# A change to a kernel

A Trainium2 kernel in raw Bass. Each change is traced through the code before it is run; then its result is given, and at the end why.

## The inputs

From the reference program:

~~~python
D_MODEL = 1024
BATCH = 1
SEQ = 128
DEPTH = 2
DEC_BATCH = 1
DEC_SEQ = 256
PAST_LEN = 128
GRID_W = 64
N_AB = (DEPTH + 1) // 2
N_C = DEPTH // 2
EPS = 1e-6
RW_HEADS = 8
RW_HEAD = 64
RW_DIM = RW_HEADS * RW_HEAD
W_LORA = 64
A_LORA = 64
G_LORA = 128
LNX_EPS = 64e-5
RW_IN = 3 * RW_DIM + W_LORA + A_LORA + G_LORA
RW_SPLITS = (RW_DIM, 2 * RW_DIM, 3 * RW_DIM, 3 * RW_DIM + W_LORA, 3 * RW_DIM + W_LORA + A_LORA)
MLA_HEADS = 4
QK_NOPE = 128
QK_ROPE = 64
QK_HEAD = QK_NOPE + QK_ROPE
V_HEAD = 128
Q_LORA = 256
KV_LORA = 128
MLA_DIM = MLA_HEADS * V_HEAD
MLA_IN = Q_LORA + KV_LORA + QK_ROPE
AB_IN = RW_IN + MLA_IN
ROPE_THETA = 10000.0
Q_BLOCK = 128
HY_SHORT = 3
HY_BANDS = 16
HY_EMB = 1 + 2 * HY_BANDS
HY_HIDDEN = 64
HY_TARGET = 1e-2
HY_FAST = 0.3
HY_SLOW = 1.5
PEER_KEYS = 128
PEER_N = PEER_KEYS * PEER_KEYS
PEER_HEADS = 8
PEER_DKEY = 256
PEER_TOPK = 16
TOKEN_BLOCK = 128
kernel_name = 'rwkv7_mla_hyena_peer_prefix_diffusion_step'
~~~

The reference program's inputs, by name, type and shape:

~~~text
x_prompt: float32 [1, 128, 1024]
x_sample: float32 [1, 256, 1024]
state_rwkv_fwd: float32 [1, 1, 8, 64, 64]
state_rwkv_bwd: float32 [1, 1, 8, 64, 64]
cache_mla_ckv: float32 [1, 1, 128, 128]
cache_mla_kpe: float32 [1, 1, 128, 64]
c: float32 [1, 1024]
c_ctx: float32 [1024]
norm_g: float32 [2, 2, 1024]
w_mod: float32 [2, 1024, 6144]
b_mod: float32 [2, 6144]
ab_w_in: float32 [1, 1024, 2240]
rw_mu: float32 [1, 1792]
rw_w0: float32 [1, 2, 512]
rw_w2: float32 [1, 2, 64, 512]
rw_a0: float32 [1, 2, 512]
rw_a2: float32 [1, 2, 64, 512]
rw_g2: float32 [1, 128, 512]
rw_k_k: float32 [1, 512]
rw_k_a: float32 [1, 512]
rw_r_k: float32 [1, 8, 64]
rw_lnx_g: float32 [1, 512]
rw_lnx_b: float32 [1, 512]
mla_q_norm: float32 [1, 256]
mla_q_up: float32 [1, 256, 768]
mla_kv_norm: float32 [1, 128]
mla_kv_up: float32 [1, 128, 1024]
mla_qn: float32 [1, 192]
mla_kn: float32 [1, 192]
ab_w_out: float32 [1, 1024, 1024]
hy_w_in: float32 [1, 1024, 3072]
hy_b_in: float32 [1, 3072]
hy_conv_w: float32 [1, 3, 3072]
hy_conv_b: float32 [1, 3072]
hy_f_w1: float32 [1, 33, 64]
hy_f_b1: float32 [1, 64]
hy_f_w2: float32 [1, 64, 64]
hy_f_b2: float32 [1, 64]
hy_f_w3: float32 [1, 64, 2048]
hy_f_freq: float32 [1, 64]
hy_bias: float32 [1, 1024]
hy_w_out: float32 [1, 1024, 1024]
peer_w_q: float32 [2, 1024, 2048]
peer_keys: float32 [2, 8, 2, 128, 128]
peer_u: float32 [2, 16384, 1024]
peer_v: float32 [2, 16384, 1024]
~~~

## The kernel

This version passes the check below. Parts that the changes do not touch are left out, as marked.

~~~python
from contextlib import ExitStack
from itertools import zip_longest
import numpy as np
import concourse.bass as bass
from concourse import mybir
F32 = mybir.dt.float32
U32 = mybir.dt.uint32
BF16 = mybir.dt.bfloat16
F32R = mybir.dt.float32r
ALU = mybir.AluOpType
ACT = mybir.ActivationFunctionType
AX = mybir.AxisListType
P = 128
D = 1024
KD = D // P
TILES = 3
T = TILES * P
# ... lines 18 to 20 left out
PAIRS = HEADS // 2
CH = 64
NCH = T // CH
MLA_HEADS = 4
QK = 192
KEYTILES = 4
SLOT = 4096
RING = 3
TOPK = 16
SIDES = 16
SLICE = 16
# ... lines 32 to 34 left out
BLOCKS = SLICE // STEPS
BUILD = 8
# ... lines 37 to 43 stand in the diff
JOB = {}
# ... lines 45 to 51 stand in the diff
for _j in range(N_JOBS):
    _uv = [_j - JOB[("uv", _l)] for _l in range(2) if 0 <= _j - JOB[("uv", _l)] < UVJOBS]
    _slot = _uv[0] % UVRING if _uv else _j % RING
    _same = [_i for _i in range(_j) if SLOT_OF[_i] == _slot]
    SLOT_OF.append(_slot)
# ... lines 57 to 66 stand in the diff
          ("norm1b", 6, 1), ("wk1", 28, 1), ("sel1", 1, 3), ("hot1", 6, 1), ("gate1b", (6, 7, 14, 15), 1)]
def plan_banks():
    used, first, groups = [0] * 8, {}, {}
    for stage, gs, n in STAGES:
        first[stage], groups[stage] = list(used), range(gs) if isinstance(gs, int) else gs
        for q in groups[stage]:
            used[q % 8] += n
    return first, groups
FIRST, GROUPS = plan_banks()
def use_of(stage, q, i=0):
    same = [g for g in GROUPS[stage] if g % 8 == q % 8]
    before = FIRST[stage][q % 8] + same.index(q)
# ... lines 79 to 90 left out
for _name, _n in [("mu", 14), ("k_k", 4), ("k_a", 4), ("r_k", 4), ("w0", 8), ("a0", 8), ("g", 32), ("b_mod", 96),
                  ("b_in", 24), ("conv_w", 72), ("conv_b", 24), ("bias", 8), ("f_b1", 1), ("f_b2", 1), ("freq", 1),
                  ("cond", 16)]:
# ... lines 94 to 97 left out
def build(nc, io):
    with ExitStack() as ctx:
        def sb(name, shape, dt=F32):
            return ctx.enter_context(nc.sbuf_tensor(name, shape, dt))
        sems = {}
        def s(name):
            if name not in sems:
                sems[name] = ctx.enter_context(nc.semaphore(name))
            return sems[name]
        ring = sb("ring", [P, RING, SLOT])
        x = sb("x", [P, TILES, D])
        cols = sb("cols", [P, N_COLS])
        modc = sb("modc", [P, 2, 48, 2])
        gsc = sb("gsc", [P, KD, 2])
        condT = sb("condT", [P, KD, 2])
        ident = sb("ident", [P, P])
        stacked = sb("stacked", [P, CH])
        iota = sb("iota", [P, P])
        rep16 = sb("rep16", [P, P * BUILD], BF16)
        ones = sb("ones", [P, P])
        headones = sb("headones", [P, P])
        stat = sb("stat", [P, 64])
        elast = sb("elast", [P, 2, PAIRS, NCH])
        coef = sb("coef", [P, PAIRS, NCH])
        shared = sb("shared", [P, 4480])
        masks = shared[:, 0:2048].rearrange("p (m c) -> p m c", m=16)
        ST = shared[:, 2048:3072].rearrange("p (s d m v) -> p s d m v", s=2, d=2, m=PAIRS)
        s0 = shared[0:64, 3072:4096].rearrange("v (d h k) -> v d h k", d=2, h=HEADS)
        scanmask = shared[:, 4096:4480]
# ... lines 127 to 130 left out
        with nc.sbuf_tensor("arena", [P, 27648], F32) as arena, nc.sbuf_tensor("hT", [P, KD, T], F32) as hT:
            pass
        wd = sb("wd", [P, 2, T, SLICE])
        xs = sb("xs", [P, 2, KD, T], F32R)
        us = sb("us", [P, 2, 2, D], F32R)
        vs = sb("vs", [P, 2, 2, D], F32R)
        gs = sb("gs", [P, 2, 2, T], F32R)
        ohA = sb("ohA", [P, 2, P, BUILD], BF16)
        ohE = sb("ohE", [P, SLICE, BUILD], BF16)
        ohB = sb("ohB", [P, 2, 3, SLICE, BUILD], BF16)
        psum = ctx.enter_context(nc.psum_tensor("psum", [P, 8, 512], F32))
        def area(off, *shape):
            n = 1
            for d in shape:
                n *= d
            assert off + n <= 27648, (off, shape)
            a = arena[:, off:off + n]
            if len(shape) == 1:
                return a
            names = "abcd"[:len(shape)]
            return a.rearrange("p (%s) -> p %s" % (" ".join(names), " ".join(names)),
                               **{names[k]: shape[k] for k in range(len(shape) - 1)})
        rkv = area(0, 12, T)
# ... lines 154 to 162 left out
        q = area(mla0 + 4160, 3, MLA_HEADS, QK)
        kx = area(mla0 + 6464, KEYTILES, MLA_HEADS, QK)
        vx = area(mla0 + 9536, KEYTILES, MLA_HEADS, P)
        qTn = area(mla0 + 11584, MLA_HEADS, T)
        qTr = area(mla0 + 13120, MLA_HEADS, T)
        kTn = area(mla0 + 14656, MLA_HEADS, 4 * P)
        kTr = area(mla0 + 16704, MLA_HEADS, 4 * P)
# ... lines 170 to 172 left out
        rows = area(mla0 + 18752, N_ROWS)
        rope = area(mla0 + 19520, 2, 2, 32)
        rtmp = area(mla0 + 19648, 4, 2, MLA_HEADS, 32)
        assert mla0 + 19648 + 1024 <= 27648
        tilde = area(5376, 8, PAIRS, T)
        gateT = area(17664, PAIRS, T)
        kk = area(19200, PAIRS, T)
        ld = area(20736, PAIRS, T)
        cum = area(22272, PAIRS, T)
        cumx = area(23808, PAIRS, T)
# ... lines 183 to 185 left out
        assert [SLOT_OF[j] for j in SCRATCH] == [0, 1]
        def transients(base, sa):
            m = [base[:, 2560 + 512 * n:3072 + 512 * n] for n in range(10)]
            return [base[:, 0:2560].rearrange("p (n m c) -> p n m c", n=5, m=PAIRS)] + m + [
                base[:, 7680:7936], base[:, 7936:8192], sa]
# ... lines 191 to 197 stand in the diff
        ysq = area(tr0 + 2048, NCH, PAIRS, CH)
        zexp = area(tr0 + 3584, 2, PAIRS, P)
        vtok = area(tr0 + 4608, NCH, PAIRS, CH)
# ... lines 201 to 230 left out
        lo = area(17024, HEADS, TOPK)
        oh = area(17152, HEADS, TOPK, TOPK)
# ... lines 233 to 238 stand in the diff
        def landed(eng, job):
            eng.wait_ge(s("landed%d" % SLOT_OF[job]), 16 * LANDING[job])
        def bank_free(eng, stage, g, i=0):
            u = use_of(stage, g, i)
            if not (isinstance(u, int) and u == 0):
                eng.wait_ge(s("bank_free%d" % (g % 8)), u)
            return psum[:, g % 8, :]
        def bank_full(eng, stage, g, i=0):
            eng.wait_ge(s("bank_full%d" % (g % 8)), use_of(stage, g, i) + 1)
            return psum[:, g % 8, :]
        def full(ins, g):
            ins.then_inc(s("bank_full%d" % (g % 8)), 1)
        def copied(eng, stage, g, i=0):
            eng.wait_ge(s("bank_free%d" % (g % 8)), use_of(stage, g, i) + 1)
        def free(ins, g):
            ins.then_inc(s("bank_free%d" % (g % 8)), 1)
# ... lines 255 to 265 left out
        def tell(eng, ins, name, value):
            ins.then_inc(s(name), 1)
            eng.wait_ge(s(name), value)
# ... lines 269 to 303 left out
        def _(sp):
            for ap, src in [(x[:, 0, :], io["x_prompt"][0]),
# ... lines 306 to 309 left out
                sp.dma_start(ap, src).then_inc(s("inputs"), 16)
            def job_load(j, k, used):
                if used is not None:
                    sp.wait_ge(s("slot_used"), used)
# ... lines 314 to 325 left out
            for l in range(2):
                first = JOB[("uv", l)]
# ... lines 328 to 333 left out
        def _(pool):
            bank_full(pool, "norm0", 5)
            for ap, src in [(masks, io["masks"]), (rows, io["rows"].to_broadcast([P, N_ROWS])),
# ... lines 337 to 341 left out
                pool.dma_start(ap, src).then_inc(s("mixer_params"), 16)
# ... lines 343 to 361 left out
            pool.wait_ge(s("scan_done"), 1)
# ... lines 363 to 371 left out
        def _(pe):
# ... lines 373 to 381 stand in the diff
                    for k in range(KD):
                        ins = mm(b[0:2, :], condT[:, k, :], w[:, k, :], start=k == 0, stop=k == KD - 1)
                        if k == 0 and job > 0:
                            hand_back(ins)
                    full(ins, n)
                def columns(n):
# ... lines 388 to 395 stand in the diff
                    if n > 0:
                        columns(n - 1)
                columns(3)
            def norm_transposes(stage):
                for t in range(TILES):
                    pe.wait_ge(s("normed"), NORM_NO[stage] * TILES + t + 1)
                    for h in range(2):
                        b = bank_free(pe, stage, 2 * t + h)
                        for k in range(4):
                            ins = nc.tensor.transpose(b[:, k * P:(k + 1) * P],
                                                      (xn, xn2)[t % 2][:, (4 * h + k) * P:(4 * h + k + 1) * P], ident[:])
                            if stage != "norm1" and t == 0 and h == 0 and k == 0:
                                hand_back(ins)
                        full(ins, 2 * t + h)
# ... lines 410 to 423 left out
            def out_product(l):
                for j in range(2):
                    job = JOB[("out", l)] + j
                    landed(pe, job)
                    w = slot(job).rearrange("p (k n) -> p k n", k=KD)
                    for t in range(TILES):
                        token_product("out%d" % l, 3 * j + t, w, 512, t, back=j == 1 and t == 0)
            def gate_rows(stage, l):
                pe.wait_ge(s("gate_cols"), GATE_NO[stage] + 1)
                for c in range(2):
                    for h in range(2):
                        g = GROUPS[stage][2 * c + h]
                        b = bank_free(pe, stage, g)
                        for k in range(4):
                            ins = mm(b[:, k * P:(k + 1) * P], gate_bc[:, 8 * c + 4 * h + k, :], ident[:],
                                     start=True, stop=True)
                            if (c, h, k) == (0, 0, 0) and (stage[-1] == "b" or stage == "gate1"):
                                hand_back(ins)
# ... lines 442 to 449 stand in the diff
            for j in range(4):
                job = JOB[("in", 0)] + j
                landed(pe, job)
                w = slot(job).rearrange("p (k n) -> p k n", k=KD)
                for m in range(4 if j < 3 else 2):
                    feature_product("in0", 4 * j + m, w, slice(m * P, (m + 1) * P), back=j > 0 and m == 0)
            job = JOB[("in", 0)] + 4
            landed(pe, job)
            for t in range(TILES):
                token_product("in0", 14 + t, slot(job).rearrange("p (k n) -> p k n", k=KD), 448, t, back=t == 0)
            small = slot(JOB[("small", 0)])
            q_up = small[:, 0:1536].rearrange("p (k n) -> p k n", k=2)
            kv_up = small[:, 1536:2560]
            w2a2 = small[:, 2560:3584].rearrange("p (d n) -> p d n", d=2)
            g2 = small[:, 3584:4096]
# ... lines 465 to 502 left out
            for h in range(MLA_HEADS):
# ... lines 504 to 506 left out
                for t in range(TILES):
                    keys = slice(0, P) if t == 0 else slice(P, 4 * P)
# ... lines 509 to 535 left out
            for d in range(2):
                for part in range(2):
                    for m in range(PAIRS):
                        g = 8 * d + 4 * part + m
                        b = bank_free(pe, "lora", g)
                        full(mm(b[:, 0:T], w2a2[:, d, m * P:(m + 1) * P], lora_rhs[:, part, :],
                                start=True, stop=True), g)
            for m in range(PAIRS):
                b = bank_free(pe, "lora", 16 + m)
                full(mm(b[:, 0:T], g2[:, m * P:(m + 1) * P], gd, start=True, stop=True), 16 + m)
            pe.wait_ge(s("mixer_params"), 16 * 8)
            for d in range(2):
                for h in range(2):
                    b = bank_free(pe, "state_in", 2 * d + h)
                    for n in range(2):
                        m = 2 * h + n
# ... lines 552 to 567 stand in the diff
                S = ST[:, 0 if stage == "scanp" else 1, d]
                def pairs(g, lhsT, rhs, n=P):
                    b = bank_free(pe, stage, sg(d, g), i)
                    for m in range(PAIRS):
                        ins = mm(b[:, m * n:(m + 1) * n], lhsT(m), rhs(m), start=True, stop=True)
                    full(ins, sg(d, g))
# ... lines 574 to 634 left out
                for m in range(PAIRS):
                    o = b[:, m * CH:(m + 1) * CH]
                    mm(o, ktok[:, m * P:(m + 1) * P], Vt[:, m * CH:(m + 1) * CH], start=True, stop=False)
                    ins = mm(o, btok[:, m * P:(m + 1) * P], SA[:, m * CH:(m + 1) * CH], start=False, stop=True)
                full(ins, sg(d, 25))
# ... lines 640 to 643 left out
            for d in range(2):
                pe.wait_ge(s("state_ready%d" % d), 3)
                b = bank_free(pe, "state_out", d)
                for m in range(PAIRS):
                    ins = nc.tensor.transpose(b[0:64, m * P:(m + 1) * P], ST[:, 0, d, m, :], ident[:])
# ... lines 649 to 660 stand in the diff
            gate_rows("gate0", 0)
            for g in range(NCH, 2 * NCH):
                copied(pe, "yT", g)
            copied(pe, "att", 5, MLA_HEADS - 1)
            out_product(0)
            def peer(l):
# ... lines 667 to 670 left out
                for j in range(4):
                    job = JOB[("wq", l)] + j
                    landed(pe, job)
                    w = slot(job).rearrange("p (k n) -> p k n", k=KD)
                    for m in range(4):
                        feature_product("wk%d" % l, WQ[4 * j + m], w, slice(m * P, (m + 1) * P), back=m == 0)
                        if m == 0 and j > 0:
                            key_products(l, j - 1)
# ... lines 679 to 685 stand in the diff
                        ins = nc.tensor.transpose(b[:, n * P:(n + 1) * P], pick[:, n, :], ident[:])
                        if n == 0 and t == (TILES - 1, 0)[l]:
                            hand_back(ins)
                    full(ins, SELG[l])
# ... lines 690 to 704 left out
            def hot(l):
# ... lines 706 to 715 left out
                def products(out, a, b, start, stop, used=False):
                    for n, (ka, kb) in enumerate(((0, 0), (0, 1), (1, 0))):
                        ins = mm(out, a[ka], b[kb], start=start and n == 0, stop=stop and n == 2,
                                 skip_group_check=True)
                        if used and n == 0:
                            ins.then_inc(s("slot_used"), 1)
# ... lines 722 to 781 left out
            for j in range(6):
                job = JOB[("in", 1)] + j
# ... lines 784 to 860 left out
        def _(dve):
# ... lines 862 to 865 left out
            def rms(ss, n, count, eps=EPS):
                a = stat[:, ss:ss + n]
                V.tensor_scalar(a, a, 1.0 / count, eps, ALU.mult, ALU.add).then_inc(s("to_root"), 1)
# ... lines 869 to 891 left out
            def add_out(stage, gate, order):
                for n in (1, 3):
                    copied(dve, gate, GROUPS[gate][n])
                for g, t, h in order:
# ... lines 896 to 902 left out
                    ins = V.tensor_tensor(xs, xs, tmp, ALU.add)
                    if g == 5:
                        x_new[0] += 1
                        tell(dve, ins, "x_new", x_new[0])
# ... lines 907 to 909 left out
            L(V.memset(ones[:], 1.0))
            dve.wait_ge(s("cond_sig"), 1)
            cond = cols[:, COLS["cond"]:COLS["cond"] + 16].rearrange("p (k c) -> p k c", k=KD)
# ... lines 913 to 919 stand in the diff
            mu = cols[:, COLS["mu"]:COLS["mu"] + 14]
            L(V.tensor_scalar(stat[:, 32:46], mu, 0.5, None, ALU.mult))
            L(V.tensor_scalar(stat[:, 46:60], mu, -1.0, 1.0, ALU.mult, ALU.add))
            for g in range(14):
                dst = rkv[:, g, :] if g < 12 else (wdad, gd)[g - 12]
                pd = pad[:, g % 2, :]
                dve.wait_ge(s("bank_free%d" % (g % 8)), use_of("in0", g) + 1)
                L(V.tensor_tensor(padt[:, 1:386], pd[:, 0:385], pd[:, 2:387], ALU.add))
                L(V.tensor_scalar(padt[:, 1:386], padt[:, 1:386], stat[:, 32 + g:33 + g], None, ALU.mult))
                om = stat[:, 46 + g:47 + g]
                L(V.scalar_tensor_tensor(dst[:, 0:P], pd[:, 1:129], om, padt[:, 1:129], ALU.mult, ALU.add))
                tell(dve, V.scalar_tensor_tensor(dst[:, P:T], pd[:, 130:386], om, padt[:, 130:386], ALU.mult, ALU.add),
# ... lines 932 to 1012 left out
            for d in range(2):
                for m in range(PAIRS):
                    copied(dve, "lora", 8 * d + m)
                    copied(dve, "lora", 8 * d + 4 + m)
                L(V.tensor_scalar(ld, ld, decay, None, ALU.mult))
                for m in range(PAIRS):
                    L(V.tensor_tensor_scan(cum[:, m, :], scanmask, ld[:, m, :], 0.0, ALU.mult, ALU.add))
                tell(dve, V.tensor_tensor(cumx, cum, ld, ALU.subtract), "cums", d + 1)
                dve.wait_ge(s("decays"), d + 1)
                tr, ta, tb, tk = (tilde[:, 4 * d + n] for n in range(4))
                L(V.tensor_tensor(tr, tr, rkv[:, 0:4, :], ALU.mult))
# ... lines 1024 to 1027 left out
                for m in range(PAIRS):
                    L(V.tensor_scalar(lr[:, m, :], lr[:, m, :], -1.0, col("k_a", m), ALU.add, ALU.mult))
                kd = cum
                L(V.scalar_tensor_tensor(kd, lr, 1.0, rkv[:, 4:8, :], ALU.add, ALU.mult))
                L(V.tensor_tensor(tk, tk, kd, ALU.mult))
                if d == 0:
                    tell(dve, V.tensor_copy(gateT, kd), "dir_done", 1)
# ... lines 1035 to 1041 stand in the diff
                    L(ins)
            tell(dve, ins, "gate_free", 1)
            L(V.memset(ST[:, 0], 0.0))
            for g in range(4):
                d, h = g // 2, g % 2
                b = bank_full(dve, "state_in", g)
                free(V.tensor_copy(ST[:, 1, d, 2 * h:2 * h + 2, :], b[:, 0:2 * CH].rearrange("p (m c) -> p m c", m=2)), g)
                copied(dve, "state_in", g)
# ... lines 1050 to 1064 stand in the diff
                c = chunk
                def expand(n):
                    src = tilde[:, 4 * d + n]
                    L(V.tensor_copy(ex[0:64, n, :, 0:CH], src[0:64, :, bass.ts(c, CH)]))
                    V.tensor_copy(ex[64:P, n, :, CH:P], src[64:P, :, bass.ts(c, CH)]).then_inc(s("expanded%d" % d), 1)
# ... lines 1070 to 1086 left out
                V.tensor_tensor(blocks(TT), blocks(TT), eye, ALU.add).then_inc(s("t_ready%d" % d), 1)
# ... lines 1088 to 1092 left out
                for lev in range(1, 6):
# ... lines 1094 to 1103 left out
                    V.tensor_copy(stat[:, 62:63], ones[:, 0:1]).then_inc(s("t_ready%d" % d), 1)
# ... lines 1105 to 1117 left out
                else:
                    ins = V.tensor_copy(stat[:, 61:62], ones[:, 0:1])
# ... lines 1120 to 1125 left out
            with dve.Fori(0, 4) as i:
                back = dve.snap(5 - i)
                enter(i * per + (c0 + 2 * per))
# ... lines 1129 to 1134 stand in the diff
            n = NCH * PAIRS
            mean, var = stat[:, 0:n], stat[:, n:2 * n]
            L(V.tensor_reduce(mean, yr, AX.X, ALU.add))
# ... lines 1138 to 1140 left out
            L(V.tensor_reduce(var, ysr, AX.X, ALU.add))
            rms(n, n, CH, LNX_EPS)
            L(V.tensor_tensor(ycr, ycr, bc(var, CH), ALU.mult))
# ... lines 1144 to 1156 stand in the diff
                free(V.tensor_tensor(vtok[:, c], b[:, 0:256].rearrange("p (m v) -> p m v", m=PAIRS), cf, ALU.mult), c)
# ... lines 1158 to 1169 stand in the diff
                norm("norm%db" % l, l, 1)
                for g, t in [(g, t) for g in range(4) for t in range(TILES)]:
# ... lines 1172 to 1239 left out
                def dense(g, tok, par):
                    dve.wait_ge(s("w_ready"), g + 1)
                    V.tensor_reduce(wd[:, par, bass.ds(tok, BUILD), :], psum[:, 7, 0:3 * SLICE * BUILD].rearrange(
                        "p (t m n) -> p t n m", t=BUILD, m=3), AX.X, ALU.add).then_inc(s("w_copied"), 1)
                def step(lin, sl, j, u, par, where):
# ... lines 1245 to 1248 left out
                    if build:
                        first = sl(SLICE * BUILD, SLICE * BUILD)
# ... lines 1251 to 1310 left out
            V.tensor_copy(stat[:, 62:63], ones[:, 0:1]).then_inc(s("slot_used"), 1)
            dve.wait_ge(s("slot_used"), JOB[("in", 1)] + 6)
# ... lines 1313 to 1377 left out
            V.tensor_copy(stat[:, 62:63], ones[:, 0:1]).then_inc(s("y_done"), 1)
        @block.scalar
        def _(act):
# ... lines 1381 to 1387 left out
            def norm(stage, l, part):
# ... lines 1389 to 1395 left out
                tell(act, ins, "x_squares", no + 1)
                root(0, 3)
                act.wait_ge(s("gsc_ready"), no + 1)
                for t in range(TILES):
                    c = 0 if t == 0 else 1
                    for h in range(2):
                        b = bank_full(act, stage, 2 * t + h)
                        for j in range(4):
                            k = 4 * h + j
# ... lines 1405 to 1420 stand in the diff
                    row(n)
                    if n > 0:
                        columns(n - 1)
                columns(3)
            def gate_rows(stage):
                for c in range(2):
                    for h in range(2):
                        g = GROUPS[stage][2 * c + h]
                        b = bank_full(act, stage, g)
                        free(A(gate_row[:, c, 512 * h:512 * h + 512], b, ACT.Copy), g)
# ... lines 1431 to 1440 stand in the diff
                if g >= 2:
                    act.wait_ge(s("shifted"), g - 1)
                b = bank_full(act, "in0", g)
                L(A(pad[:, g % 2, 1:129], b[:, 0:P], ACT.Copy))
                free(A(pad[:, g % 2, 130:386], b[:, P:T], ACT.Copy), g)
            for t in range(TILES):
                b = bank_full(act, "in0", 14 + t)
                free(A(mla[:, t, :], b[:, 0:448], ACT.Copy), 14 + t)
# ... lines 1449 to 1476 left out
            for h in range(MLA_HEADS):
                if h > 0:
                    bank_full(act, "att", 4, h - 1)
                for t, (o, n) in enumerate(((0, 1), (1, 3), (4, 3))):
# ... lines 1481 to 1487 left out
                    A(stat[:, 60:61], ones[:, 0:1], ACT.Copy).then_inc(s("exps"), 1)
# ... lines 1489 to 1495 left out
            A(lora_rhs[64:P, 1, :], wdad[64:P, :], ACT.Copy).then_inc(s("lora_in"), 1)
# ... lines 1497 to 1500 left out
            for d in range(2):
                if d == 0:
                    act.wait_ge(s("kk_ready"), 1)
                else:
                    act.wait_ge(s("dir_done"), 1)
                for part, (dst, name) in enumerate(((ld, "w0"), (lr, "a0"))):
                    for m in range(PAIRS):
                        g = 8 * d + 4 * part + m
                        b = bank_full(act, "lora", g)
# ... lines 1510 to 1515 left out
                for n, (dst, src, sign) in enumerate((((tr, cum, 1.0), (ta, cumx, 1.0), (tb, cum, -1.0)),
                                                      ((tr, cumx, -1.0), (ta, cum, -1.0), (tb, cumx, 1.0)))[d]):
                    ins = A(dst, src, ACT.Exp, scale=sign)
# ... lines 1519 to 1524 stand in the diff
                free(A(gateT[:, m, :], b[:, 0:T], ACT.Copy), 16 + m)
            def scan_item(stage, i, d, base, chunk):
                ex, NT, NTm, Tm, TT, Pm, KT, RkT, RbT, ktok, btok, Vt, Xt, SA = scan_mem[d]
                for n, src in ((3, tilde[:, 4 * d + 3]), (4, rkv[:, 8:12, :])):
                    L(A(ex[0:64, n, :, 0:CH], src[0:64, :, bass.ts(chunk, CH)], ACT.Copy))
                    A(ex[64:P, n, :, CH:P], src[64:P, :, bass.ts(chunk, CH)], ACT.Copy).then_inc(s("expanded%d" % d), 1)
                yield
                for g, dst in ((1, NT), (5, ktok), (6, btok), (7, Vt)):
                    b = bank_full(act, stage, sg(d, g), i)
                    free(A(dst, b[:, 0:dst.shape[1]], ACT.Copy), sg(d, g))
                g = 8
                for lev in range(1, 6):
                    yield
                    b = bank_full(act, stage, sg(d, g), i)
                    free(A(Pm, b, ACT.Copy), sg(d, g))
# ... lines 1540 to 1551 left out
            for d in range(2):
                b = bank_full(act, "state_out", d)
                free(A(s0[:, d].rearrange("v h k -> v (h k)"), b[0:64, :], ACT.Copy), d)
                copied(act, "state_out", d)
                A(stat[:, 60:61], ones[:, 0:1], ACT.Copy).then_inc(s("state_copied"), 1)
                act.wait_ge(s("state_copied"), d + 1)
            with act.Fori(0, 4) as i:
                back = act.snap(5 - i)
# ... lines 1560 to 1566 stand in the diff
                landed(act, JOB[("keys", l)])
                A(subkeys.rearrange("p a n -> p (a n)"), slot(JOB[("keys", l)])[:, 0:2048],
                  ACT.Copy).then_inc(s("subkeys_in"), 1)
                def scores(g):
                    for t in range(TILES):
                        b = bank_full(act, "wk%d" % l, KEYG[t][g])
                        free(A(sc[:, 4 * g:4 * g + 4, t, :], blocks(b), ACT.Copy), KEYG[t][g])
                for g in range(16):
                    b = bank_full(act, "wk%d" % l, WQ[g])
                    free(A(qT[:, g, :], b[:, 0:T], ACT.Copy), WQ[g])
                    if g > 0 and g % 4 == 0:
                        scores(g // 4 - 1)
# ... lines 1579 to 1585 stand in the diff
                    free(A(sel[:, 0:3, t * P:(t + 1) * P], b[:, 0:384].rearrange("p (n c) -> p n c", n=3), ACT.Copy),
                         SELG[l])
                j0 = JOB[("uv", l)]
                c0 = P * l
                A(xs[:, 0], hT[:], ACT.Copy).then_inc(s("x_hi"), 1)
                def u_part(u):
                    A(us[:, u % 2, 0, :], table(j0, u)[0], ACT.Copy).then_inc(s("u_hi"), 1)
                def step(lin, sl, j, u, par, where):
                    n = lin(STEPS, c0 + u)
                    if where != "end":
                        if u % 2 == 1:
                            job = j0 + (u + 1) // 2
                            act.wait_ge(s("landed%d" % SLOT_OF[job]), lin(16, 16 * LANDING[job]))
# ... lines 1599 to 1601 left out
                    A(vs[:, u % 2, 0, :], table(j0, u)[1], ACT.Copy).then_inc(s("v_hi"), 1)
                    act.wait_ge(s("h_ready"), n + 1)
                    at_least(act, "g_made", n - 1)
                    A(gel[:, u % 2, :], psum[:, 6, 0:T], ACT.Gelu_apprx_tanh).then_inc(s("gelu_done"), 1)
                    act.wait_ge(s("g_made"), n + 1)
                    A(gs[:, u % 2, 0, :], gw[:, u % 2, :], ACT.Copy).then_inc(s("g_hi"), 1)
                landed(act, j0)
                u_part(0)
                def first_dense(g, tok, par):
                    act.wait_ge(s("w_ready"), g + 1)
                    A(wd[:, 0, bass.ds(tok, BUILD), :], psum[:, 6 + par, 0:SLICE * BUILD].rearrange(
                        "p (t n) -> p t n", t=BUILD), ACT.Copy).then_inc(s("w_copied"), 1)
# ... lines 1614 to 1649 left out
def weight_jobs(w):
    n = -(-w.shape[1] // 512)
    out = np.zeros((n, P, KD, 512), np.float32)
    for j in range(n):
        part = w[:, 512 * j:512 * (j + 1)]
        out[j, :, :, :part.shape[1]] = part.reshape(KD, P, -1).transpose(1, 0, 2)
    return out.reshape(n, P, SLOT)
# ... lines 1657 to 1686 left out
    for L, o in ((P, 0), (2 * P, P)):
# ... lines 1688 to 1694 left out
def scan_masks():
    j, t = np.arange(P)[:, None] % CH, np.arange(P)[None, :] % CH
    out = []
    for d in range(2):
        for lev in range(6):
# ... lines 1700 to 1703 left out
            out.append(m)
    out += [j < t, j <= t, j > t, j >= t]
    return np.stack(out, 1).astype(np.float32)
def fill(n):
    return np.zeros((P, n), np.float32)
def kernel(**inputs):
# ... lines 1710 to 1712 left out
    f = np.float32
    zpos, window = hyena_constants()
# ... lines 1715 to 1721 stand in the diff
            small[:, 0:1536] = a["mla_q_up"][0].reshape(2, P, 768).transpose(1, 0, 2).reshape(P, 1536)
            small[:, 1536:2560] = a["mla_kv_up"][0]
# ... lines 1724 to 1730 stand in the diff
            win[:, 0:3072] = window.reshape(P, 3072)
            flt[0:64, 0:2048] = a["hy_f_w3"][0]
# ... lines 1733 to 1741 left out
            jobs += [win[None], flt[None], dft[None], weight_jobs(a["hy_w_out"][0])]
        keys = fill(SLOT)
        keys[:, 0:2048] = a["peer_keys"][l].reshape(SIDES, P, P).transpose(2, 0, 1).reshape(P, 2048)
# ... lines 1745 to 1800 left out
~~~

## The check

Each version is built for the chip and then run in the instruction-level simulator with its race detector on. The run must end, and the outputs must be finite and agree with the reference within bounds. A version can fail by a data race, a semaphore race, a deadlock, NaN or inf, wrong values, a read of memory that it has not written, or a refusal by the build. The simulator fills memory that was never written with NaN and refuses most reads of bytes that still belong to an earlier tile.

## Change 1, to the kernel above

~~~diff
--- before.py
+++ after.py
@@ -37,7 +37,8 @@
 PER_STEP = T // BUILD // SLICE
 NG = T // BUILD
 UVJOBS = 64
-JOB_COUNTS = [[("mod", 12), ("in", 5), ("small", 1), ("scratch", 2), ("out", 2), ("keys", 1), ("wq", 4), ("mod1", 12),
+JOB_COUNTS = [[("mod", 4), ("in", 5), ("small", 1), ("mod0b", 8), ("scratch", 2), ("out", 2), ("keys", 1), ("wq", 4),
+               ("mod1", 12),
                ("uv", UVJOBS)],
               [("in", 6), ("window", 1), ("filter", 1), ("dft", 1), ("out", 2), ("keys", 1),
                ("wq", 4), ("uv", UVJOBS)]]
@@ -45,7 +46,7 @@
 N_JOBS = 0
 for _l, _jobs in enumerate(JOB_COUNTS):
     for _name, _n in _jobs:
-        JOB[("mod", 1) if _name == "mod1" else (_name, _l)] = N_JOBS
+        JOB[{"mod": "mod0", "mod1": "sel0"}.get(_name, _name), _l] = N_JOBS
         N_JOBS += _n
 SLOT_OF, BEFORE, LANDING = [], [], []
 SCRATCH = [JOB[("scratch", 0)], JOB[("scratch", 0)] + 1]
@@ -57,10 +58,10 @@
     BEFORE.append(_same[-1] if _same else -1)
     LANDING.append(len([_i for _i in _same if _i not in SCRATCH]) + 1)
 SCAN_GROUPS = tuple(sorted(8 * (_g // 4) + 4 * _d + _g % 4 for _d in range(2) for _g in range(26)))
-STAGES = [("mod0", 8, 3), ("norm0", 6, 1), ("in0", 17, 1), ("qkvT", 3, 1), ("up", 14, 1), ("headT", 16, 1),
-          ("att", 6, MLA_HEADS), ("knorm", 4, 1), ("lora", 20, 1), ("state_in", 4, 1), ("coef", 1, 1),
+STAGES = [("mod0", 8, 1), ("norm0", 6, 1), ("in0", 17, 1), ("qkvT", 3, 1), ("up", 14, 1), ("headT", 16, 1),
+          ("att", 6, MLA_HEADS), ("knorm", 4, 1), ("lora", 20, 1), ("mod0b", 8, 2), ("state_in", 4, 1),
           ("scanp", SCAN_GROUPS, 2), ("state_out", 2, 1), ("scans", SCAN_GROUPS, 4),
-          ("yT", 12, 1), ("gate0", 4, 1), ("out0", 6, 1), ("norm0b", 6, 1), ("wk0", 28, 1),
+          ("coef", (6,), 1), ("yT", 12, 1), ("gate0", 4, 1), ("out0", 6, 1), ("norm0b", 6, 1), ("wk0", 28, 1),
           ("sel0", 9, 3), ("hot0", 6, 1), ("gate0b", (6, 7, 14, 15), 1),
           ("norm1", 6, 1), ("in1", 24, 1), ("hid", 2, 1), ("filt", 12, 1), ("norm_f", 4, 1),
           ("filtF", 12, 1), ("zT", 6, 1), ("zF", 12, 1), ("conv", 8, 1), ("gate1", 4, 1), ("out1", 6, 1),
@@ -191,7 +192,7 @@
         scan_mem = [transients(arena[:, tr0:tr0 + 8192], area(tr0 + 8192, 256)), transients(flat, area(4608, 256))]
         y = area(1536, NCH, PAIRS, CH)
         lora_rhs = area(26880, 2, T)
-        bexp = area(26880, 2, P)
+        bexp = hT[:, 0, 0:256].rearrange("p (b n) -> p b n", b=2)
         bonus_w = area(0, PAIRS, T)
         lnx = area(tr0, 2, PAIRS, CH)
         yc = area(tr0 + 512, NCH, PAIRS, CH)
@@ -233,6 +234,8 @@
         pick = area(19200, 3, P)
         subkeys = area(20480, SIDES, P)
         modrow = area(22528, 2, 512)
+        MODROW = {"mod0": modrow, "sel0": modrow,
+                  "mod0b": hT[:].rearrange("p k t -> p (k t)")[:, 0:1024].rearrange("p (b n) -> p b n", b=2)}
         block = ctx.enter_context(nc.Block())
         def slot(job):
             return ring[:, SLOT_OF[job], :]
@@ -373,9 +376,9 @@
             mm = nc.tensor.matmul
             def hand_back(ins, jobs=1):
                 ins.then_inc(s("slot_used"), jobs)
-            def adaln_jobs(l, stage, i):
+            def adaln_jobs(stage, i):
                 def row(n):
-                    job = JOB[("mod", l)] + 4 * i + n
+                    job = JOB[(stage, 0)] + 4 * i + n
                     w = slot(job).rearrange("p (k n) -> p k n", k=KD)
                     landed(pe, job)
                     b = bank_free(pe, stage, n, i)
@@ -388,8 +391,10 @@
                     copied(pe, stage, n, i)
                     b = bank_free(pe, stage, 4 + n, i)
                     for m in range(4):
-                        ins = nc.tensor.transpose(b[:, 2 * m:2 * m + 2], modrow[0:2, n % 2, m * P:(m + 1) * P],
-                                                  ident[0:2, 0:2])
+                        ins = nc.tensor.transpose(b[:, 2 * m:2 * m + 2],
+                                                  MODROW[stage][0:2, n % 2, m * P:(m + 1) * P], ident[0:2, 0:2])
+                        if (stage, i, n, m) == ("mod0b", 1, 3, 0):
+                            hand_back(ins)
                     full(ins, 4 + n)
                 for n in range(4):
                     row(n)
@@ -442,8 +447,7 @@
                         full(ins, g)
             pe.wait_ge(s("inputs"), 16 * 8)
             pe.wait_ge(s("cond_ready"), 1)
-            for i in range(3):
-                adaln_jobs(0, "mod0", i)
+            adaln_jobs("mod0", 0)
             norm_transposes("norm0")
             copied(pe, "norm0", 4)
             copied(pe, "norm0", 5)
@@ -552,16 +556,9 @@
                         ins = nc.tensor.transpose(b[:, n * 64:(n + 1) * 64],
                                                   s0[:, d, 2 * m:2 * m + 2, :].rearrange("v h k -> v (h k)"),
                                                   ident[0:64, 0:64])
-                        if (d, h, n) == (0, 0, 0):
-                            hand_back(ins)
                     full(ins, 2 * d + h)
-            b = bank_free(pe, "coef", 0)
-            for n in range(PAIRS * NCH):
-                pe.wait_ge(s("bonus_exp"), n + 1)
-                ins = mm(b[:, n:n + 1], bexp[:, n % 2, :], ones[:, 0:1], start=True, stop=True)
-                if n < PAIRS * NCH - 1:
-                    ins.then_inc(s("bonus_mm"), 1)
-            full(ins, 0)
+            for i in range(2):
+                adaln_jobs("mod0b", i)
             def scan_item(stage, i, d, base):
                 ex, NT, NTm, Tm, TT, Pm, KT, RkT, RbT, ktok, btok, Vt, Xt, SA = scan_mem[d]
                 r_, a_, b_, k_, v_ = (ex[:, n] for n in range(5))
@@ -649,12 +646,19 @@
                 full(ins, d)
             with pe.Fori(0, 4) as i:
                 both(scan_item("scans", i, d, 2) for d in range(2))
+            b = bank_free(pe, "coef", 6)
+            for n in range(PAIRS * NCH):
+                pe.wait_ge(s("bonus_exp"), n + 1)
+                ins = mm(b[:, n:n + 1], bexp[:, n % 2, :], ones[:, 0:1], start=True, stop=True)
+                if n < PAIRS * NCH - 1:
+                    ins.then_inc(s("bonus_mm"), 1)
+            full(ins, 6)
             for part, name in enumerate(("vexp_ready", "yexp_ready")):
                 for c in range(NCH):
                     pe.wait_ge(s(name), c + 1)
                     b = bank_free(pe, "yT", NCH * part + c)
                     for m in range(PAIRS):
-                        ins = mm(b[:, m * CH:(m + 1) * CH], zexp[:, part, m, :], stacked[:], start=True, stop=True)
+                        ins = mm(b[:, m * CH:(m + 1) * CH], zexp[:, c % 2, m, :], stacked[:], start=True, stop=True)
                         if (part, c, m) == (0, 0, 0):
                             hand_back(ins, len(SCRATCH))
                     full(ins, NCH * part + c)
@@ -679,7 +683,7 @@
                 key_products(l, 3)
                 for t in range(TILES):
                     if l == 0:
-                        adaln_jobs(1, "sel0", t)
+                        adaln_jobs("sel0", t)
                     pe.wait_ge(s("picked%d" % l), t + 1)
                     b = bank_free(pe, "sel%d" % l, SELG[l], t)
                     for n in range(3):
@@ -913,7 +917,7 @@
             tell(dve, V.tensor_tensor(condT[:], condT[:], cond, ALU.mult), "cond_ready", 1)
             L(V.tensor_copy(rep16.rearrange("p (n t) -> p n t", t=BUILD), bc(iota[:], BUILD)))
             for n in range(4, 8):
-                copied(dve, "mod0", n, 2)
+                copied(dve, "mod0", n)
             norm("norm0", 0, 0)
             bank_full(dve, "norm0", 5)
             tell(dve, V.memset(pad, 0.0), "pad_zero", 1)
@@ -1035,7 +1039,6 @@
                 else:
                     L(V.tensor_tensor(gateT, gateT, kd, ALU.add))
             L(V.tensor_tensor(bonus_w, gateT, rkv[:, 0:4, :], ALU.mult))
-            L(V.memset(bexp, 0.0))
             for m in range(PAIRS):
                 ins = V.tensor_scalar(bonus_w[:, m, :], bonus_w[:, m, :], col("r_k", m), None, ALU.mult)
                 if m < PAIRS - 1:
@@ -1050,15 +1053,6 @@
             L(V.memset(y, 0.0))
             for d in range(2):
                 tell(dve, V.memset(scan_mem[d][0], 0.0), "state_ready%d" % d, 1)
-            for n in range(PAIRS * NCH):
-                m, c = n // NCH, n % NCH
-                if n >= 2:
-                    dve.wait_ge(s("bonus_mm"), n - 1)
-                L(V.tensor_copy(bexp[0:64, n % 2, 0:CH], bonus_w[0:64, m, c * CH:(c + 1) * CH]))
-                tell(dve, V.tensor_copy(bexp[64:P, n % 2, CH:P], bonus_w[64:P, m, c * CH:(c + 1) * CH]), "bonus_exp", n + 1)
-            b = bank_full(dve, "coef", 0)
-            free(V.tensor_copy(coef[:].rearrange("p m c -> p (m c)"), b[:, 0:PAIRS * NCH]), 0)
-            copied(dve, "coef", 0)
             def scan_item(stage, i, d, base, chunk, seq):
                 ex, NT, NTm, Tm, TT, Pm, KT, RkT, RbT, ktok, btok, Vt, Xt, SA = scan_mem[d]
                 S = ST[:, seq, d]
@@ -1129,6 +1123,7 @@
                 both(scan_item("scans", i, d, 2, (i + 2, back)[d], 1) for d in range(2))
             enter(c0 + 6 * per)
             bank_full(dve, "scans", sg(1, 25), 3)
+            L(V.memset(bexp, 0.0))
             tell(dve, V.memset(zexp, 0.0), "scan_done", 1)
             yr = y.rearrange("p c m v -> p (c m) v")
             ycr, ysr = (a.rearrange("p c m v -> p (c m) v") for a in (yc, ysq))
@@ -1144,13 +1139,9 @@
             dve.wait_ge(s("lnx_loaded"), 16 * 4)
             for m, op in ((0, ALU.mult), (1, ALU.add)):
                 L(V.tensor_tensor(yc, yc, lnx[:, m].unsqueeze(1).to_broadcast([P, NCH, PAIRS, CH]), op))
-            def expand_z(part, src, c, name):
-                if c > 0:
-                    bank_full(dve, "yT", NCH * part + c - 1)
-                L(V.tensor_copy(zexp[0:64, part, :, 0:CH], src(0)))
-                tell(dve, V.tensor_copy(zexp[64:P, part, :, CH:P], src(1)), name, c + 1)
-            for c in range(NCH):
-                expand_z(0, lambda h, c=c: rkv[64 * h:64 * h + 64, 8:12, c * CH:(c + 1) * CH], c, "vexp_ready")
+            bank_full(dve, "coef", 6)
+            free(V.tensor_copy(coef[:].rearrange("p m c -> p (m c)"), psum[:, 6, 0:PAIRS * NCH]), 6)
+            copied(dve, "coef", 6)
             for c in range(NCH):
                 b = bank_full(dve, "yT", c)
                 cf = coef[:, :, c:c + 1].to_broadcast([P, PAIRS, CH])
@@ -1158,12 +1149,21 @@
                 copied(dve, "yT", c)
                 L(V.tensor_tensor(yc[:, c], yc[:, c], vtok[:, c], ALU.add))
             copied(dve, "lora", 19)
+            def expand_y(c):
+                if c > 1:
+                    bank_full(dve, "yT", NCH + c - 2)
+                L(V.tensor_copy(zexp[0:64, c % 2, :, 0:CH], yc[0:64, c]))
+                tell(dve, V.tensor_copy(zexp[64:P, c % 2, :, CH:P], yc[64:P, c]), "yexp_ready", c + 1)
+            expand_y(0)
             for c in range(NCH):
-                expand_z(1, lambda h, c=c: yc[64 * h:64 * h + 64, c], c, "yexp_ready")
+                if c < NCH - 1:
+                    expand_y(c + 1)
                 g = NCH + c
                 b = bank_full(dve, "yT", g)
                 free(V.tensor_tensor(hT[:, 0:4, c * CH:(c + 1) * CH], b[:, 0:256].rearrange("p (m v) -> p m v", m=PAIRS),
                                      gateT[:, :, c * CH:(c + 1) * CH], ALU.mult), g)
+            for n in range(4, 8):
+                copied(dve, "mod0b", n, 1)
             gate_columns("gate0", 0, 2)
             add_out("out0", "gate0", [(3 * j + t, t, j) for j in range(2) for t in range(TILES)])
             def peer(l):
@@ -1405,16 +1405,16 @@
                             ins = A(hT[:, k, t * P:(t + 1) * P], b[:, j * P:(j + 1) * P], ACT.Identity,
                                     bias=modc[:, l, 24 * part + k, c:c + 1], scale=gsc[:, k, c:c + 1])
                         free(ins, 2 * t + h)
-            def adaln_jobs(l, stage, i):
+            def adaln_jobs(l, stage, i, first):
                 def row(n):
                     if n > 1:
                         bank_full(act, stage, 2 + n, i)
                     b = bank_full(act, stage, n, i)
-                    free(A(modrow[0:2, n % 2, :], b[0:2, :], ACT.Copy), n)
+                    free(A(MODROW[stage][0:2, n % 2, :], b[0:2, :], ACT.Copy), n)
                 def columns(n):
                     b = bank_full(act, stage, 4 + n, i)
                     for m in range(4):
-                        j = 16 * i + 4 * n + m
+                        j = 4 * (first + n) + m
                         ins = A(modc[:, l, j, :], b[:, 2 * m:2 * m + 2], ACT.Identity, bias=col("b_mod", 48 * l + j))
                     free(ins, 4 + n)
                 for n in range(4):
@@ -1431,10 +1431,7 @@
             act.wait_ge(s("inputs"), 16 * 8)
             cond = cols[:, COLS["cond"]:COLS["cond"] + 16].rearrange("p (k c) -> p k c", k=KD)
             A(condT[:], cond, ACT.Sigmoid).then_inc(s("cond_sig"), 1)
-            for i in range(3):
-                if i > 0:
-                    bank_full(act, "mod0", 7, i - 1)
-                adaln_jobs(0, "mod0", i)
+            adaln_jobs(0, "mod0", 0, 0)
             norm("norm0", 0, 0)
             act.wait_ge(s("pad_zero"), 1)
             for g in range(14):
@@ -1519,6 +1516,10 @@
                     if n < 2:
                         L(ins)
                 tell(act, ins, "decays", d + 1)
+            for i in range(2):
+                if i > 0:
+                    bank_full(act, "mod0b", 7, i - 1)
+                adaln_jobs(0, "mod0b", i, 4 + 4 * i)
             act.wait_ge(s("gate_free"), 1)
             for m in range(PAIRS):
                 b = bank_full(act, "lora", 16 + m)
@@ -1560,7 +1561,23 @@
                 enter(i * per + (c0 + 2 * per))
                 both(scan_item("scans", i, d, 2, (i + 2, back)[d]) for d in range(2))
             enter(c0 + 6 * per)
+            act.wait_ge(s("scan_done"), 1)
+            for n in range(PAIRS * NCH):
+                m, c = n // NCH, n % NCH
+                if n >= 2:
+                    act.wait_ge(s("bonus_mm"), n - 1)
+                L(A(bexp[0:64, n % 2, 0:CH], bonus_w[0:64, m, c * CH:(c + 1) * CH], ACT.Copy))
+                A(bexp[64:P, n % 2, CH:P], bonus_w[64:P, m, c * CH:(c + 1) * CH], ACT.Copy).then_inc(s("bonus_exp"), 1)
             root(24, 24)
+            for c in range(NCH):
+                if c > 1:
+                    bank_full(act, "yT", c - 2)
+                for h in range(2):
+                    ins = A(zexp[64 * h:64 * h + 64, c % 2, :, CH * h:CH * h + CH],
+                            rkv[64 * h:64 * h + 64, 8:12, c * CH:(c + 1) * CH], ACT.Copy)
+                    if h == 0:
+                        L(ins)
+                ins.then_inc(s("vexp_ready"), 1)
             gate_rows("gate0")
             def peer(l):
                 norm("norm%db" % l, l, 1)
@@ -1579,7 +1596,7 @@
                 scores(3)
                 for t in range(TILES):
                     if l == 0:
-                        adaln_jobs(1, "sel0", t)
+                        adaln_jobs(1, "sel0", t, 4 * t)
                     act.wait_ge(s("shifted_tops"), 3 * l + t + 1)
                     A(pick[:, 2, :], pick[:, 2, :], ACT.Exp).then_inc(s("tops_exp"), 1)
                     b = bank_full(act, "sel%d" % l, SELG[l], t)
@@ -1715,7 +1732,8 @@
     jobs = []
     for l in range(2):
         if l == 0:
-            jobs.append(weight_jobs(a["w_mod"][0]))
+            mod = weight_jobs(a["w_mod"][0])
+            jobs.append(mod[0:4])
             w = a["ab_w_in"][0]
             jobs += [weight_jobs(w[:, :1792]), weight_jobs(w[:, 1792:])]
             small = fill(SLOT)
@@ -1724,7 +1742,7 @@
             small[0:64, 2560:3584] = a["rw_w2"][0].transpose(1, 0, 2).reshape(64, 1024)
             small[64:P, 2560:3584] = a["rw_a2"][0].transpose(1, 0, 2).reshape(64, 1024)
             small[:, 3584:4096] = a["rw_g2"][0]
-            jobs += [small[None], np.zeros((2, P, SLOT), np.float32), weight_jobs(a["ab_w_out"][0])]
+            jobs += [small[None], mod[4:12], np.zeros((2, P, SLOT), np.float32), weight_jobs(a["ab_w_out"][0])]
         else:
             jobs.append(weight_jobs(a["hy_w_in"][0]))
             win, flt, dft = fill(SLOT), fill(SLOT), fill(SLOT)
~~~

### Trace

1. The hunks in order.
- JOB_COUNTS: "mod" 12 becomes "mod" 4, and "mod0b" 8 follows "small". Ring jobs and slots shift.
- JOB keys: "mod0" and "sel0" replace ("mod", l).
- STAGES: mod0 goes from 3 rounds to 1. ("mod0b", 8, 2) is put between lora and state_in. coef becomes group 6 after scans.
- bexp moves to hT[:, 0, 0:256]. MODROW gives mod0b the first 1024 columns of flat hT.
- PE adaln_jobs: stage names, MODROW, a hand_back at ("mod0b", 1, 3, 0).
- PE start: one mod0 round.
- PE after state_in: its hand_back and the coef loop go, and two mod0b rounds come.
- PE after the scans: coef on bank 6, and zexp indexed by c % 2.
- PE sel0 call renamed.
- DVE: copied("mod0", n), bexp memset moved, bonus loop removed, coef copy moved, expand_y, copied("mod0b", n, 1).
- ACT: adaln_jobs with `first`, one mod0 round, mod0b after "decays", bonus and v expansions after the scans.
- Host: mod[0:4] first, mod[4:12] after small.

2. Job numbers. mod0 is 0-3, in 4-8, small 9, mod0b 10-17, scratch 18 and 19. 18 % 3 = 0 and 19 % 3 = 1, so the assert on SCRATCH holds. The host list has the same order: 4, 5, 1, 8, 2. JOB[("mod0", 0)] and JOB[("sel0", 0)] are both written by the dict lookup; "mod0b" keeps its own name. Names and data agree.

3. Hand-backs. Are all jobs still returned once? Row n of a job does `if k == 0 and job > 0: hand_back(ins)`. Job 10's first matmul returns small (9), which replaces the removed hand_back in state_in. Jobs 11 to 17 return 10 to 16. Job 17 is returned at `("mod0b", 1, 3, 0)`, after row(3) in PE order. Job 3 is returned by the first norm0 transpose. The count balances.

4. mod0 at the start. Columns j = 4*(0+n)+m cover 0..15, which norm part 0 needs as bias (k in 0..7) and presumably as scale. `copied(dve, "mod0", n)` with i = 0 matches one round. Rounds 0 and 1 of mod0b give `first` 4 and 8, hence j 16..31 and 32..47. All 48 columns are covered.

5. Bank counts. plan_banks walks STAGES in list order, and `bank_free` waits until bank_free reaches all uses listed before. The list therefore has to be the PE's issue order on each bank. Bank 0 is counted by hand up to lora: mod0 1, norm0 1 (group 0), in0 3 (0, 8, 16), qkvT 1, up 2 (0, 8), headT 2, att 4 (group 0, four rounds), knorm 1, lora 3 (0, 8, 16). That is 18. mod0b adds 2, so FIRST["state_in"][0] = 20.

6. The PE's order in the code. After the lora products comes `pe.wait_ge(s("mixer_params"), 16 * 8)`, then the state_in loop with `b = bank_free(pe, "state_in", 2 * d + h)`, and only after its `full(ins, 2 * d + h)` stands `for i in range(2): adaln_jobs("mod0b", i)`. The first trip, d = 0 and h = 0, waits for bank_free0 >= 20. How many frees can exist then? Each free on bank 0 is made by a reader that first passes bank_full0, and the PE has filled bank 0 only 18 times. The two missing ones are the rows of mod0b, which the PE issues later on the same queue. bank_free0 stops at 18 at most, and the PE waits for ever.

7. Could something else supply those counts? The printed `free` follows a bank_full wait in every case. Lines 79-81, the end of use_of, are left out, but `before = FIRST[stage][q % 8] + same.index(q)` is printed and the mod0b entries are in it. The earlier version listed lora, state_in, coef and issued them in that order, so no slack of two stands in the counts. The question closes as a real cycle.

8. The ACT side, taken independently. After "decays" ACT runs adaln_jobs(0, "mod0b", 0, 4), whose row(0) waits `bank_full(act, "mod0b", 0, 0)`, that is bank_full0 >= 19. Only afterwards come `act.wait_ge(s("gate_free"), 1)` and `free(A(gateT[:, m, :], b[:, 0:T], ACT.Copy), 16 + m)`. lora 16 is bank 0's 18th use, so before mod0b ACT leaves bank_free0 at 17. The PE would need bank_free0 >= 18 for mod0b row 0, and ACT frees it only after seeing mod0b row 0 full. This is a second cycle: even if state_in did not come first, PE and ACT would wait on each other.

9. Would DVE break it? DVE tells "gate_free" after its lora work, then waits at `bank_full(dve, "state_in", g)`. It frees neither lora 16..19 nor mod0b. It stops there.

10. Does a race come before the stall? The mod0b weights load into slots 1 and 2 (jobs 10 and 11) after jobs 7 and 8 of "in" are handed back; the wait's value is in left-out lines, but the job-to-slot rule is the same as before. The modrow writes into hT come after bank_full of mod0b and are never reached. hT is read by in0 only before that. No earlier conflict shows.

11. The scratch slots. The first 2560 columns of `transients(flat, ...)` for d = 1, if flat is slots 0 and 1 as the SCRATCH assert suggests (its definition is left out), would be cleared by `V.memset(scan_mem[d][0], 0.0)` right after the state_in copies. Job 15 of mod0b uses slot 0 while no printed wait stands between. That would be a possible race, but DVE never passes state_in, so it cannot be met first.

12. The late hunks, briefly. zexp by c % 2: ACT's v expansion for c > 1 waits yT c - 2, and expand_y(0) and expand_y(1) follow DVE's bank_full of yT up to 5, so those halves are read out. bexp in hT is memset before "scan_done", which ACT awaits, and bonus_mm guards its reuse. ACT copies between SBUF operands are legal. coef on bank 6 is listed after scans and issued after them. DVE waits `copied(dve, "coef", 6)`. Nothing here alters the finding.

13. Weighing. The wait at the first state_in transpose for bank_free0 >= 20 against at most 18 is certain on every schedule, and the ACT order for lora 16..19 makes a second certain cycle. The scratch-slot memset lies behind both. The forecast is that the run stops with PE, ACT and DVE waiting on each other.

Verdict before the run: it deadlocks (chance of passing: 3 in 100).

### Result

The version deadlocked.

~~~text
DeadlockException: Deadlock detected!
simulate(): machine quiescent with 29 timeline(s) still parked — deadlock:
  core 0 I-15359: parked on SemWait { wait: SyncWait { sync_type: semaphore, id: 113, ant_name: Some("bank_full0"), wait_mode: sem_ge_imm, wait_value: Some(19), wait_reg: None }, receive_overhead_ns: 8 }
  core 0 I-17246: parked on SemWait { wait: SyncWait { sync_type: semaphore, id: 104, ant_name: Some("slot_used"), wait_mode: sem_ge_reg, wait_value: None, wait_reg: Some("SP_tmp_70") }, receive_overhead_ns: 0 }
  core 0 I-253: parked on SemWait { wait: SyncWait { sync_type: semaphore, id: 109, ant_name: Some("bank_free1"), wait_mode: sem_ge_reg, wait_value: None, wait_reg: Some("Pool_tmp_250") }, receive_overhead_ns: 35 }
  core 0 I-7824: parked on SemWait { wait: SyncWait { sync_type: semaphore, id: 113, ant_name: Some("bank_full0"), wait_mode: sem_ge_imm, wait_value: Some(21), wait_reg: None }, receive_overhead_ns: 7 }
[cut]
~~~

## Trying a fix

Steps 6 and 8 found both cycles: `bank_full0` 19 is ACT at mod0b row 0, and 21 is DVE at state_in; PE's line is cut. PE must issue mod0b before state_in, which also orders step 11's memset; ACT must free lora 16 to 19 before mod0b.

~~~diff
--- before.py
+++ after.py
@@ -548,4 +548,6 @@
                 b = bank_free(pe, "lora", 16 + m)
                 full(mm(b[:, 0:T], g2[:, m * P:(m + 1) * P], gd, start=True, stop=True), 16 + m)
+            for i in range(2):
+                adaln_jobs("mod0b", i)
             pe.wait_ge(s("mixer_params"), 16 * 8)
             for d in range(2):
@@ -558,6 +560,4 @@
                                                   ident[0:64, 0:64])
                     full(ins, 2 * d + h)
-            for i in range(2):
-                adaln_jobs("mod0b", i)
             def scan_item(stage, i, d, base):
                 ex, NT, NTm, Tm, TT, Pm, KT, RkT, RbT, ktok, btok, Vt, Xt, SA = scan_mem[d]
@@ -1517,12 +1517,12 @@
                         L(ins)
                 tell(act, ins, "decays", d + 1)
+            act.wait_ge(s("gate_free"), 1)
+            for m in range(PAIRS):
+                b = bank_full(act, "lora", 16 + m)
+                free(A(gateT[:, m, :], b[:, 0:T], ACT.Copy), 16 + m)
             for i in range(2):
                 if i > 0:
                     bank_full(act, "mod0b", 7, i - 1)
                 adaln_jobs(0, "mod0b", i, 4 + 4 * i)
-            act.wait_ge(s("gate_free"), 1)
-            for m in range(PAIRS):
-                b = bank_full(act, "lora", 16 + m)
-                free(A(gateT[:, m, :], b[:, 0:T], ACT.Copy), 16 + m)
             def scan_item(stage, i, d, base, chunk):
                 ex, NT, NTm, Tm, TT, Pm, KT, RkT, RbT, ktok, btok, Vt, Xt, SA = scan_mem[d]
~~~

PE and ACT now both follow STAGES: lora, mod0b, state_in. `gate_free` needs only lora work and "decays", so no cycle remains there. DVE clears the scratch after state_in, hence after PE has read jobs 15 and 16. Job 10 still returns small after its last lora use. The risk lies in left-out users of hT or of the ring and in the late bonus code, which has not yet run; the printed counts agree, so a pass is likely. Chance of passing: 80 in 100.

The patched version passed the check.

The run confirms both moves together; neither was tested alone, nor the patched version on a chip. It cures the fault and keeps the change: state_in and the DVE clears behind it wait for mod0b, as the order in `STAGES` already asked. "PE must issue mod0b before state_in" holds for `STAGES` as listed; the table could instead list state_in first, with a separate wait before the scratch memset. That the memset lies in the ring is a guess, since the definition of `flat` is left out.

## Why change 1 failed

`plan_banks` numbers a bank's uses in `STAGES` order, and `bank_free` waits for every use listed before. Each queue must therefore issue or free a bank's uses in that order. Before the change lora, state_in and coef were listed as they were issued, and ACT had no later stage ahead of its last lora copies.

These are ordinary semaphore waits that nothing can satisfy, a cause of hangs that the Trainium skill's "Debugging Trainium Hangs" names, so a chip would hang too.

The trace in hindsight. Steps 5, 6 and 8 decided it and hold: the count of bank 0 and the two orders against it.

The failing message as printed, with the PE's line cut, could not separate step 8's cycle from the first. The patched version mends both at once, so no run shows either alone; the code shows that each would stall.

Step 11's doubt rests on the left-out definition of `flat`. In the patched version the PE fills state_in only after its mod0b work, so the DVE's second memset follows the reads of jobs 15 and 16. No run shows the race itself.

Step 12's late hunks had not been reached in the failing run; the pass now covers them.

To carry over. When a stage is added to a table that numbers the uses of shared PSUM banks, compare the table's order with the producer's issue order on each bank. Check also that each reader frees an earlier use before it waits for a later one on that bank.
